# A change to a kernel

A Trainium2 kernel in raw Bass. Each change is traced through the code before it is run; then its result is given, and at the end why.

## The inputs

From the reference program:

~~~python
D_MODEL = 1024
BATCH = 1
SEQ = 256
DEPTH = 2
HEAD_DIM = 64
DIFF_HEADS = 4
DIFF_VDIM = 2 * HEAD_DIM
SB_HEADS = 8
DIFF_WIDTH = DIFF_HEADS * DIFF_VDIM
SB_WIDTH = SB_HEADS * HEAD_DIM
MIX_WIDTH = DIFF_WIDTH + SB_WIDTH
DIFF_QK = DIFF_HEADS * 2 * HEAD_DIM
SB_QK = SB_HEADS * HEAD_DIM
IN_WIDTH = 2 * DIFF_QK + DIFF_WIDTH + 2 * SB_QK + SB_WIDTH
Q_BLOCK = 128
PEER_HEADS = 8
N_KEYS = 128
N_EXPERTS = N_KEYS * N_KEYS
PEER_TOPK = 16
HALF_Q = 128
QUERY_DIM = 2 * HALF_Q
TOKEN_CHUNK = 128
DEEPNORM_ALPHA = (2.0 * DEPTH) ** 0.25
DEEPNORM_BETA = (8.0 * DEPTH) ** -0.25
LN_EPS = 1e-5
RMS_EPS = 1e-5
DH = 64
QBLK = 128
NSA_HEADS = 8
NSA_GROUPS = 2
NSA_R = NSA_HEADS // NSA_GROUPS
L_CMP = 32
D_CMP = 16
CMP_HIDDEN = 128
L_SLC = 64
N_SEL = 8
WINDOW = 512
MLA_HEADS = 4
MLA_NOPE = 64
MLA_ROPE = 32
MLA_V = 64
MLA_Q_LORA = 384
MLA_KV_LORA = 128
ROPE_THETA = 10000.0
FOX_HEADS = 4
XA_HEADS = 4
MEM_LEN = 256
D_FF = 4 * D_MODEL
T5_BUCKETS = 32
T5_MAX_DIST = 128
NEG = -1e30
def setup_inputs(seed=0):
    out = dict(first_inputs(seed))
    for name, value in second_inputs(seed + 1).items():
        if name != "x":
            out[name + "_2"] = value
    return out
def setup_inputs(seed=0):
    import zlib
    import numpy as np
    out = dict(_drawn_inputs(seed))
    spreads = {}
    factors = {'lam_q2': 3.022,
     'subln_g': 4.596,
     'cmp_pe_2': 7.113,
     'mla_q_norm_2': 8.0,
     'mla_kv_norm_2': 8.0}
    for name, (base, spread) in spreads.items():
        noise = np.random.default_rng([zlib.crc32(name.encode()), seed]).standard_normal(out[name].shape)
        drawn = base * np.exp(spread * noise) if base else spread * noise
        out[name] = __import__('jax').numpy.asarray(drawn.astype(out[name].dtype))
    for name, factor in factors.items():
        out[name] = (out[name] * factor).astype(out[name].dtype)
    return out
~~~

## The kernel

This version passes the check below. Parts that the changes do not touch are left out, as marked.

~~~python
import itertools
import math
from contextlib import ExitStack
import numpy as np
import concourse.bass as bass
from concourse import mybir
F32 = mybir.dt.float32
F32R = mybir.dt.float32r
U32 = mybir.dt.uint32
ALU = mybir.AluOpType
ACT = mybir.ActivationFunctionType
AX = mybir.AxisListType
P = 128
SEQ, D = 256, 1024
TT = SEQ // P
KC = D // P
LAYERS = 2
SLOTS = 4
TILE = 2048
NEG = -1e30
ALPHA = (2.0 * LAYERS) ** 0.25
HD = 64
A_SMALL = 0
A_PROJ = 1
# ... lines 25 to 27 left out
A_WQ = A_KEYS + 1
A_EXP = A_WQ + 8
N_EXPERTS = 16384
PAIRS = N_EXPERTS // 256
A_LN2 = A_EXP + 2 * PAIRS
A_TILES = A_LN2 + 1
B_SMALL = 0
B_PROJ = 1
# ... lines 36 to 48 left out
MLP_PAIRS = 16
B_LN3 = B_MLP + 2 * MLP_PAIRS
B_TILES = B_LN3 + 1
assert A_TILES % SLOTS == 0 and B_TILES % SLOTS == 0
ALL_TILES = LAYERS * (A_TILES + B_TILES)
BLK = 16
GATES = SEQ * P // 2
# ... lines 56 to 63 stand in the diff
                  ("strict", 384), ("negstrict", 384), ("cum", 256), ("rope", 64), ("cmpok", 30), ("bucket", 384),
                  ("eps", 3)]:
    CONST[_name] = slice(_at, _at + _n)
    _at += _n
CONST_COLS = _at
# ... lines 69 to 76 left out
class Steps:
# ... lines 78 to 80 left out
    def after(self, ins):
        self.n += 1
        ins.then_inc(self.sem, 1)
# ... lines 84 to 87 left out
def program(nc, stream, x_in, consts, table, scratch, out):
    ctx = ExitStack()
    with ctx:
# ... lines 91 to 95 left out
        xT = sb("xT", [P, KC, SEQ])
        cs = sb("cs", [P, CONST_COLS])
        tab = sb("tab", [32, 8])
# ... lines 99 to 101 left out
        arena = sb("arena", [P, ARENA])
# ... lines 103 to 113 left out
        ps = [ctx.enter_context(nc.psum_tensor(f"ps{i}", [P, 512], F32)) for i in range(8)]
# ... lines 115 to 118 left out
        def part(name, *shape, dt=F32R):
# ... lines 120 to 122 left out
        tile_h = part("tile_h", 2, TILE)
        x_h, x_l = part("x_h", KC, SEQ), part("x_l", KC, SEQ)
# ... lines 125 to 136 left out
        at = [0]
        def room(n, start=None):
            if start is not None:
                at[0] = start
            at[0] += n
            assert at[0] <= ARENA
            return arena[:, at[0] - n:at[0]]
        def slot(k):
            return ring[:, k % SLOTS, :]
        def low_of(k):
            return ring_l[:, k % SLOTS, :]
        def chunks(k):
            return slot(k).rearrange("p (c n) -> p c n", c=KC)
        slot_full = [sem(f"slot_full{s}") for s in range(SLOTS)]
        tile_done = sem("tile_done")
# ... lines 152 to 155 left out
        xt_mm, xt_ready = sem("xt_mm"), sem("xt_ready")
        dve_step = sem("dve_step")
        stored = sem("stored")
        PA, PB = A_TILES // SLOTS, B_TILES // SLOTS
        def arrived(eng, block, l, k, i=0):
            base = l * PA if block == 1 else l * PB + LAYERS * PA
            eng.wait_ge(slot_full[k % SLOTS], (base + i + (k // SLOTS + 1)) * 16)
# ... lines 163 to 165 left out
        def up_features(w, src, bank):
            for fb in range(2):
                for c in range(KC):
                    last = nc.tensor.matmul(ps[bank][:, fb * SEQ:(fb + 1) * SEQ], w[:, c, fb * P:(fb + 1) * P],
                                            src[:, c, :], start=(c == 0), stop=(c == KC - 1))
            return last
        def up_piece(kind, w, src, bank, first, last):
            for m in range(first, last):
                a, c = divmod(m, KC)
                lhs, rhs = (w[:, c, a * P:(a + 1) * P], src[:, c, :]) if kind == "features" else \
                    (src[:, c, a * P:(a + 1) * P], w[:, c, :])
                ins = nc.tensor.matmul(ps[bank][:, a * 256:a * 256 + 256], lhs, rhs, start=(c == 0), stop=(c == KC - 1))
            return ins
        def up_tokens(w, src, bank, n=256):
            for tt in range(TT):
                for c in range(KC):
                    last = nc.tensor.matmul(ps[bank][:, tt * 256:tt * 256 + n], src[:, c, tt * P:(tt + 1) * P],
                                            w[:, c, 0:n], start=(c == 0), stop=(c == KC - 1))
            return last
# ... lines 185 to 192 left out
        def down_by_tokens(tiles, first, ready=None):
            def some(tt, half, which):
                w, lhs = tiles[which]
# ... lines 196 to 235 left out
        def act_turned(act, m, tt, first, last, which=None):
            for c in range(first, last):
# ... lines 238 to 240 left out
                if which is None:
                    ins = nc.scalar.activation(to, src, ACT.Copy)
                else:
                    ins = nc.scalar.activation(to, src, ACT.Identity, bias=gb[:, which, 1, c:c + 1],
                                               scale=gb[:, which, 0, c:c + 1])
                ins.then_inc(xt_ready, 1)
        def act_norm(act, n, which, other=None):
# ... lines 248 to 405 left out
        S = room(1024).rearrange("p (u m k) -> p u m k", u=2, m=2)
# ... lines 407 to 437 left out
        proj_ev = sem("proj_ev")
        lam_sum, lam_exp = sem("lam_sum"), sem("lam_exp")
        o_copied, ms_ready, ms_root, o_scaled, ot_mm, mix_ready = (
            sem(n) for n in ("o_copied", "ms_ready", "ms_root", "o_scaled", "ot_mm", "mix_ready"))
# ... lines 442 to 449 left out
        hi_ready, lo_ready, xh_ready, xl_ready = sem("hi_ready"), sem("lo_ready"), sem("xh_ready"), sem("xl_ready")
# ... lines 451 to 459 left out
        def diff_scores(w, m, out):
            part = slice(64 * m, 64 * m + 64)
# ... lines 462 to 479 left out
        def tile_chunks(t):
            return t.rearrange("p (c n) -> p c n", c=KC)
        def pe_up(pe, k, s, g, i, j, between=None):
# ... lines 483 to 485 left out
            for fb in range(2):
                out = ps[4 + j % 2][:, fb * SEQ:(fb + 1) * SEQ]
                f = slice(fb * P, (fb + 1) * P)
                for c in range(KC):
                    nc.tensor.matmul(out, uh[:, c, f], x_h[:, c, :], start=(c == 0), stop=False)
                    nc.tensor.matmul(out, uh[:, c, f], x_l[:, c, :], start=False, stop=False)
                    ins = nc.tensor.matmul(out, ul[:, c, f], x_h[:, c, :], start=False, stop=(c == KC - 1))
# ... lines 493 to 495 left out
        def pe_up_block(pe, k, s, g, x_split):
            with pe.Fori(0, BLK // 4) as i:
                pe.wait_ge(xl_ready, x_split + 1)
                for j in range(4):
                    pe_up(pe, k, s, g, i, j)
        def pe_down_block(pe, k, s, g, first, last):
            def add(i, j, opens=False):
                pe.wait_ge(lo_ready, 2 * s + 8 * i + (2 * j + 2))
                pe.wait_ge(u_w, g + 4 * i + (j + 1))
                for b in range(2):
                    for tt in range(TT):
                        for half in range(2):
                            ins = products(j, b, tt, half, opens and b == 0)
                ins.then_inc(tile_done, 1)
            def products(j, b, tt, half, start=False, stop=False):
                t = slice(b * SEQ + tt * P, b * SEQ + (tt + 1) * P)
                wh, wl = w_hl[j % 2][:, 0, t], w_hl[j % 2][:, 1, t]
# ... lines 513 to 518 left out
            def add_last_two(i):
                pe.wait_ge(lo_ready, 2 * s + 8 * i + 6)
# ... lines 521 to 524 left out
                pe.wait_ge(lo_ready, 2 * s + 8 * i + 8)
                pe.wait_ge(u_w, g + 4 * i + 4)
                for b in range(2):
                    for half in range(2):
                        ins = products(3, b, 0, half, stop=(b == 1))
                ins.then_inc(acc_first, 1)
                for half in range(2):
                    ins = products(2, 1, 1, half)
                    if half:
                        ins.then_inc(tile_done, 1)
                    products(3, 0, 1, half)
                    ins = products(3, 1, 1, half, stop=True)
                    if half == 0:
                        ins.then_inc(acc_first, 1)
                ins.then_inc(tile_done, 1)
# ... lines 540 to 544 left out
                    add(i, j)
            if last:
# ... lines 547 to 552 stand in the diff
            for hf in range(2):
                n = slice(1024 * hf, 1024 * hf + 1024)
                nc.scalar.activation(tile_h[:, j % 2, n], slot(k + j)[:, n], ACT.Copy).then_inc(hi_ready, 1)
# ... lines 556 to 559 left out
        def act_up_block(act, block, l, k, func, between=None, split=0):
            def part(i, first):
# ... lines 562 to 572 left out
        def act_down_block(act, block, l, k, g, func, between=None):
            def part(i, first):
                for j in range(4):
# ... lines 576 to 579 left out
                    nc.scalar.activation(w_hl[j % 2][:, 0, :], hbuf[:, bass.ds(4 * i + j, 1), :].rearrange("p o n -> p (o n)"),
                                         ACT.Copy).then_inc(wh_ready, 1)
# ... lines 582 to 586 left out
        def dve_low(dve, k, s, i, j):
            for hf in range(2):
                n = slice(1024 * hf, 1024 * hf + 1024)
                dve.wait_ge(hi_ready, 2 * s + 8 * i + (2 * j + hf + 1))
                nc.vector.tensor_tensor(low_of(k + j)[:, n], slot(k + j)[:, n], tile_h[:, j % 2, n].bitcast(F32),
                                        ALU.subtract).then_inc(lo_ready, 1)
# ... lines 593 to 598 left out
        def dve_down_block(dve, k, s, g, factor, gates_built=None):
            with dve.Fori(0, BLK // 4) as i:
                if gates_built is not None:
                    dve.wait_ge(gate_ev, gates_built + 2)
                for j in range(4):
# ... lines 604 to 607 left out
                    dve_low(dve, k, s, i, j)
# ... lines 609 to 615 stand in the diff
            nc.vector.tensor_tensor(x_l[:, :, :], xT[:, :, :], x_h[:, :, :].bitcast(F32), ALU.subtract)\
                .then_inc(xl_ready, 1)
        GROUPS = SEQ // 8
        GROUPS_PER_UP = GROUPS // BLK
        def pe_block1(pe, l):
            def small_and_norm_read():
                norm_read(pe, 2 * l)
                pe.wait_ge(small_read, l + 1)
# ... lines 624 to 639 stand in the diff
                        if n >= 3:
                            pe.wait_ge(proj_ev, l * 12 + 6 + (n - 2))
                    last = up_piece("features" if n < 4 else "tokens", chunks(k), xT, (7, 2, 3)[n % 3], m, m + 1)
                    if m == 15:
# ... lines 644 to 650 stand in the diff
                bank = ps[4 + h % 4]
                if h >= 4:
                    pe.wait_ge(z_kept, l * 8 + (h - 3))
                nc.tensor.matmul(bank[:, 0:SEQ], qk[part, kk, 0:P], qk[part, q, :], start=True, stop=True)
                nc.tensor.matmul(bank[:, SEQ:SEQ + P], qk[part, kk, P:SEQ], qk[part, q, P:SEQ],
                                 start=True, stop=True).then_inc(z_mm, 1)
            def sb_sums(h):
# ... lines 658 to 660 left out
                f, bank = sb_l[:, h, :], ps[4 + h % 2]
# ... lines 662 to 665 left out
            def sb_values(h):
                pe.wait_ge(z_w, l * 8 + (h + 1))
                bank = ps[6 + h // 2 % 2]
                part = slice(64 * (h % 2), 64 * (h % 2) + 64)
# ... lines 670 to 676 left out
            def out_piece(j, first):
# ... lines 678 to 682 left out
                                            start=(j == 0 and b == 0), stop=False)
# ... lines 684 to 689 stand in the diff
                    last = nc.tensor.transpose(ps[2 + tt][:, h * P:(h + 1) * P], O[:, tt, h * P:(h + 1) * P], ident)
                last.then_inc(ot_mm, 1)
            pe.wait_ge(z_kept, l * 8 + 8)
# ... lines 693 to 698 stand in the diff
                last = out_piece(h // 4, h % 4 * 2)
                if h % 4 == 3:
                    last.then_inc(tile_done, 1)
# ... lines 702 to 710 left out
            def norm_and_keys_read():
                norm_read(pe, 2 * l + 1)
                pe.wait_ge(keys_ready, l + 1)
                pe.sem_inc(tile_done, 1)
# ... lines 715 to 725 left out
            for h in range(8):
# ... lines 727 to 729 left out
                up = up_features(chunks(A_WQ + h), xT, 4 + h % 2) if h else \
                    up_as_turned(pe, 2 * l + 1, chunks(A_WQ), 4, norm_and_keys_read)
                up.then_inc(tile_done, 1)
                if h:
# ... lines 734 to 740 stand in the diff
                pe.wait_ge(u_act, g + 4 * i + (j + 1))
                up_features(chunks(k), xT, 4 + j % 2).then_inc(tile_done, 1)
# ... lines 743 to 761 left out
            late = GROUPS // (BLK - EARLY)
            for j in range(EARLY, BLK):
# ... lines 764 to 766 left out
                for n in range(late):
                    gate_rows(base + (j - EARLY) * late, n - n % 2, n % 2)
                    for m in range(16 * n // late, 16 * (n + 1) // late):
                        fb, c = divmod(m, KC)
                        last = nc.tensor.matmul(ps[4 + j % 2][:, fb * SEQ:(fb + 1) * SEQ], w[:, c, fb * P:(fb + 1) * P],
                                                xT[:, c, :], start=(c == 0), stop=(c == KC - 1))
# ... lines 773 to 789 stand in the diff
                finished(act, 1, l, A_PROJ + j)
                src = ps[bank][:, :].rearrange("p (a n) -> p a n", a=2)
                n = j % 6
                if n < 4:
                    to = 8 * (j // 6) + 2 * n
                    scale = HD ** -0.5 if n < 2 else 1.0
                    nc.scalar.activation(qk[:, to:to + 2, :], src, ACT.Copy, scale=scale).then_inc(proj_ev, 1)
                else:
# ... lines 798 to 807 stand in the diff
            act.wait_ge(pv_mm, l * UNITS_A + UNITS_A)
            for tt in range(TT):
                nc.scalar.activation(O[:, tt, :], ps[tt][:, :], ACT.Copy).then_inc(o_copied, 1)
# ... lines 811 to 814 left out
            def sb_out(pair):
                act.wait_ge(z_pv, l * 8 + (2 * pair + 2))
                nc.scalar.activation(mixT[:, 4 + pair, :], ps[6 + pair % 2][:, 0:SEQ], ACT.Copy).then_inc(z_out, 1)
# ... lines 818 to 825 left out
            nc.scalar.activation(rs, ms, ACT.Sqrt, scale=1.0 / P, bias=cs[:, CONST["eps"]][:, 0:1]).then_inc(ms_root, 1)
            for half in range(2):
# ... lines 828 to 833 stand in the diff
                                     ps[2 + tt][:, :].rearrange("p (h q) -> p h q", h=4), ACT.Copy,
# ... lines 835 to 844 left out
            nc.scalar.activation(keys, slot(A_KEYS), ACT.Copy).then_inc(keys_ready, 1)
            act_norm(act, l * 2, 0)
            def queries_out(h):
                finished(act, 1, l, A_WQ + h)
                nc.scalar.activation(q2[:, 2 * h:2 * h + 2, :], ps[4 + h % 2][:, :].rearrange("p (a n) -> p a n", a=2),
                                     ACT.Copy).then_inc(wq_ev, 1)
            queries_out(0)
            for h in range(8):
                if h < 7:
                    queries_out(h + 1)
                act.wait_ge(key_mm, l * 8 + (h + 1))
# ... lines 856 to 862 stand in the diff
            for tt in range(TT):
                act.wait_ge(g_diff, l * TT + (tt + 1))
                nc.scalar.activation(gexp[:, tt, :, :], gexp[:, tt, :, :], ACT.Exp).then_inc(g_exp, 1)
            for j in range(EARLY - 8):
                act_apply(act, 1, l, A_EXP, 2, j, ACT.Gelu)
            for tt in range(TT):
                act.wait_ge(sel_mm, l * TT + (tt + 1))
                nc.scalar.activation(selT[:, 0:3, tt * P:(tt + 1) * P, :],
                                     ps[tt][:, 0:3 * P].rearrange("p (s t) -> p s t", s=3).unsqueeze(3)
                                     .to_broadcast([P, 3, P, 2]), ACT.Copy).then_inc(sel_ev, 1)
            def gate_out(base, n, at, b):
                act.wait_ge(hot_mm, base + n + (b + 3))
                nc.scalar.activation(arena[:, bass.ds(at, 512)], ps[6 + b][:, :], ACT.Copy).then_inc(gate_ev, 1)
            base = l * (2 * GROUPS)
            late = GROUPS // (BLK - EARLY)
# ... lines 878 to 895 left out
        def dve_block1(dve, l):
# ... lines 897 to 901 left out
            dve.wait_ge(xt_ready, 4 * KC * l + 2 * KC)
            nc.vector.tensor_copy(gb[:, 0:2, :, :].rearrange("p n s c -> p (n s c)"), small[:, A_GB:A_GB + 4 * KC])
            step.after(nc.vector.tensor_tensor(lam2.rearrange("p (a n) -> p a n", a=2), lq[:, :, 0, :], lq[:, :, 1, :],
                                               ALU.mult))
# ... lines 906 to 911 stand in the diff
            dve_units(dve, step, l * UNITS_A, diff_units, diff_scale)
            strict, negstrict = cs[:, CONST["strict"]], cs[:, CONST["negstrict"]]
# ... lines 914 to 928 left out
            dve.wait_ge(o_copied, l * TT + TT)
# ... lines 930 to 1044 left out
            carry_wait()
            base = l * (2 * GROUPS)
# ... lines 1047 to 1054 stand in the diff
            dve_up_block(dve, k + 2 * BLK, s + BLK)
            dve_down_block(dve, k + 3 * BLK, s + 2 * BLK, g + BLK, gate(2 * BLK))
# ... lines 1057 to 1067 left out
        at[0] = 0
# ... lines 1069 to 1078 left out
        assert at[0] <= shared_top - 3 * 1024
        at[0] = shared_top
        T = room(8 * 256).rearrange("p (h k) -> p h k", h=8)
        smB = room(TILE)
        sig_at = at[0]
        cT = room(4 * SEQ).rearrange("p (b n) -> p b n", b=4)
        mq = room(TT * 384).rearrange("p (t h n) -> p t h n", t=TT, h=4)
        mk = room(TT * 384).rearrange("p (t h n) -> p t h n", t=TT, h=4)
        sig = room(12 * 512, sig_at).rearrange("p (i b n) -> p i b n", i=4, b=3)
        mv2 = room(TT * 256).rearrange("p (t h n) -> p t h n", t=TT, h=4)
        mqT = room(4 * SEQ).rearrange("p (h n) -> p h n", h=4)
        mkT = room(4 * SEQ).rearrange("p (h n) -> p h n", h=4)
        lfb = room(TT * 512).rearrange("p (t h n) -> p t h n", t=TT, h=4)
        xb = room(32 * 64).rearrange("p (l s g n) -> p l s g n", l=32, s=2, g=2)
        hid = room(64).rearrange("p (s n) -> p s n", s=2)
        kcT = room(32)
        vc = room(2 * HD)
        cS = room(TT * 8 * 16).rearrange("p (t h n) -> p t h n", t=TT, h=8)
        oT = room(8 * SEQ).rearrange("p (b n) -> p b n", b=8)
        merged = room(8 * SEQ).rearrange("p (b n) -> p b n", b=8)
        late = room(3 * 1024)
        PcT = late[:, 0:TT * 1024].rearrange("p (t h q) -> p t h q", t=TT, h=8)
        xq = room(2 * SEQ).rearrange("p (b n) -> p b n", b=2)
        xk = room(2 * SEQ).rearrange("p (b n) -> p b n", b=2)
        xv = room(TT * 256).rearrange("p (t n) -> p t n", t=TT)
        xo = room(2 * SEQ).rearrange("p (b n) -> p b n", b=2)
        sq = merged[:, 0:4, :].rearrange("p (t b) n -> p t (b n)", t=TT)
        rt = room(6 * 64).rearrange("p (s h n) -> p s h n", s=6, h=4)
        rk = room(TT * 32).rearrange("p (t n) -> p t n", t=TT)
        gsig = room(TT * 24).rearrange("p (t h b) -> p t h b", t=TT, b=3)
        rms = room(4).rearrange("p (t s) -> p t s", t=TT)
        rmr = room(4).rearrange("p (t s) -> p t s", t=TT)
        fy, fa, fe, fl, flf = (room(8) for _ in range(5))
        negcum = room(8).rearrange("p (t h) -> p t h", t=TT)
        cmax, csum = (room(16).rearrange("p (t h) -> p t h", t=TT) for _ in range(2))
        bd = room(384)
        b_ev, b_rms, b_root, b_scaled, c_mm, c_ev = (
            sem(n) for n in ("b_ev", "b_rms", "b_root", "b_scaled", "c_mm", "c_ev"))
        q_mm, kv_mm, kv_ev, mla_ready, mt_mm, mt_ev = (
            sem(n) for n in ("q_mm", "kv_mm", "kv_ev", "mla_ready", "mt_mm", "mt_ev"))
# ... lines 1119 to 1124 left out
        t_mm, t_ev, t_out, t_in, t_flip, t_ready = (
            sem(n) for n in ("t_mm", "t_ev", "t_out", "t_in", "t_flip", "t_ready"))
# ... lines 1127 to 1157 left out
        def b_scores(w, m, out):
            kind, pair, qt = w["kind"], w["pair"], w["qt"]
            q = slice(qt * P, (qt + 1) * P)
            part = slice(64 * m, 64 * m + 64)
# ... lines 1162 to 1175 left out
        def b_values(w, m, pt):
            kind, pair, qt = w["kind"], w["pair"], w["qt"]
            part = slice(64 * m, 64 * m + 64)
            col = qt * P
            h = 2 * pair + m
            if kind in (1, 2):
                bank, v = pair, (lambda kt: vsw[:, kt, (kind - 1) * P + (pair // 2) * HD:][:, 0:HD])
            elif kind == "mla":
                bank, col, v = pair, col + SEQ, (lambda kt: mv2[:, kt, h, :])
            elif kind == "fox":
                bank, col, v = 2 + pair, col + SEQ, (lambda kt: fv[:, kt, h * HD:(h + 1) * HD])
            else:
                bank, v = pair, (lambda kt: xv[:, kt, h * HD:(h + 1) * HD])
# ... lines 1189 to 1198 left out
        def pe_block2(pe, l):
            norm = 2 * LAYERS + 3 * l
            def small_and_norm_read():
                norm_read(pe, norm)
                pe.wait_ge(small_read, LAYERS + l + 1)
# ... lines 1204 to 1217 stand in the diff
            pe.wait_ge(xb_ready, l + 1)
            for j in range(2):
                arrived(pe, 2, l, B_CMP + j)
# ... lines 1221 to 1225 left out
                last.then_inc(tile_done, 1)
# ... lines 1227 to 1254 left out
            for tt in range(TT):
                for h in range(8):
                    part = slice(64 * (h % 2), 64 * (h % 2) + 64)
# ... lines 1258 to 1294 left out
            for i in range(4):
# ... lines 1296 to 1306 left out
                last.then_inc(tile_done, 1)
            pe.wait_ge(br_used, l * 4 + 3)
            for j in range(2):
                arrived(pe, 2, l, B_MIX + j)
                down(slot(B_MIX + j), lambda i, tt: merged[:, 2 * j + i, tt * P:(tt + 1) * P], j == 0,
                     False).then_inc(tile_done, 1)
# ... lines 1313 to 1319 left out
            up_features(chunks(B_XK), chunks(B_MEM), 7).then_inc(tile_done, 1)
            pe_turn_x(pe, norm, [0])
            arrived(pe, 2, l, B_XV)
            up_tokens(chunks(B_XV), chunks(B_MEM), 0).then_inc(tile_done, 2)
            pe.wait_ge(x_ev, l * 3 + 1)
            pe_turn_x(pe, norm, [1])
            arrived(pe, 2, l, B_XQ)
            up_as_turned(pe, norm + 1, chunks(B_XQ), 4, lambda: norm_read(pe, norm + 1)).then_inc(tile_done, 1)
            pe.wait_ge(x_ev, l * 3 + 3)
            pe_units(pe, done_b + l * UNITS_B + len(mix_units), mem_units, b_scores, b_values)
            pe.wait_ge(xo_ev, l * 2 + 2)
# ... lines 1331 to 1341 stand in the diff
                for j in range(4):
                    pe_up(pe, B_MLP, s, g, i, j)
            pe_down_block(pe, B_MLP + BLK, s + BLK, g, True, True)
            pe_turn_x(pe, norm + 2)
        done_b = LAYERS * UNITS_A
# ... lines 1347 to 1353 stand in the diff
                nc.scalar.activation(dests[j], src, ACT.Copy, scale=HD ** -0.5 if j in (0, 1, 5) else 1.0)\
                    .then_inc(b_ev, 1)
            act.wait_ge(b_ev, l * 12 + 12)
# ... lines 1357 to 1374 left out
            nc.scalar.activation(kcT[:, 0:2 * N_CMP], ps[6][:, 0:2 * N_CMP], ACT.Copy).then_inc(kc_ev, 1)
            nc.scalar.activation(vc[0:N_CMP, :], ps[7][0:N_CMP, 0:P], ACT.Copy).then_inc(kc_ev, 1)
            for tt in range(TT):
# ... lines 1378 to 1380 left out
                nc.scalar.activation(mv2[:, tt, :, :], kv[:, :, HD:2 * HD], ACT.Copy).then_inc(kv_ev, 1)
# ... lines 1382 to 1397 left out
            def gate_out(n):
                finished(act, 2, l, B_GATE + n)
                nc.scalar.activation(sig[:, n // 3, n % 3, :], ps[7][:, :], ACT.Copy).then_inc(fill_ev, 1)
            def heads_out(b):
                act.wait_ge(pv_mm, done_b + l * UNITS_B + (20, 20, 22, 24)[b])
                nc.scalar.activation(oT[:, 2 * b:2 * b + 2, :], ps[b][:, :].rearrange("p (a n) -> p a n", a=2),
                                     ACT.Copy).then_inc(ob_ev, 1)
# ... lines 1405 to 1416 left out
            def memory_out(i):
                finished(act, 2, l, (B_XK, B_XV)[i])
                nc.scalar.activation((xk, xv)[i], ps[(7, 0)[i]][:, :].rearrange("p (a n) -> p a n", a=2),
                                     ACT.Copy).then_inc(x_ev, 1)
            act_norm(act, norm, 0, memory_out)
            finished(act, 2, l, B_XQ)
            nc.scalar.activation(xq, ps[4][:, :].rearrange("p (a n) -> p a n", a=2), ACT.Copy,
# ... lines 1424 to 1426 left out
            for b in range(2):
# ... lines 1428 to 1434 stand in the diff
        def dve_block2(dve, l):
            step = Steps(dve, dve_step, LAYERS * DVE_A, DVE_B, l)
            arrived(dve, 2, l, B_SMALL)
            dve.wait_ge(xt_ready, 6 * KC * l + (4 * LAYERS + 2) * KC)
# ... lines 1439 to 1445 stand in the diff
                    for s in range(2):
                        rows = slice(HD * s, HD * s + HD)
                        src = kvc[rows, g, 16 * part:16 * part + 16 * N_CMP].rearrange("p (n l) -> p l n", l=16)
                        pe_ = smB[rows, B_PE + 16 * part:B_PE + 16 * part + 16].unsqueeze(2)\
                            .to_broadcast([HD, 16, N_CMP])
# ... lines 1451 to 1456 stand in the diff
            nc.vector.tensor_reduce(rms[:, :, 1], sq[:, :, 384:512], AX.X, ALU.add).then_inc(b_rms, 1)
# ... lines 1458 to 1529 left out
            for i in range(4):
# ... lines 1531 to 1536 left out
                nc.vector.tensor_tensor(merged[:, 2 * i:2 * i + 2, :].rearrange("p a n -> p (a n)"), sig[:, i, 0, :],
                                        sig[:, i, 2, :], ALU.add).then_inc(br_used, 1)
            norm = 2 * LAYERS + 3 * l
# ... lines 1540 to 1547 stand in the diff
                for j in range(4):
                    dve_low(dve, B_MLP, s, i, j)
# ... lines 1550 to 1555 stand in the diff
        def _(sp):
            sp.dma_start(x[:, :, :], x_in.rearrange("(t p) n -> p t n", p=P)).then_inc(loaded, 16)
            sp.dma_start(cs[:, :], consts[:, :]).then_inc(loaded, 16)
            sp.dma_start(tab[:, :], table[:, :]).then_inc(loaded, 16)
            for s in range(SLOTS):
                sp.dma_start(slot(s), stream[s, :, :]).then_inc(slot_full[s], 16)
            with sp.Fori(1, ALL_TILES // SLOTS) as g:
                for s in range(SLOTS):
                    sp.wait_ge(tile_done, 4 * g + (s - 2))
# ... lines 1565 to 1571 left out
        def _(pool):
            pool.wait_ge(t_ev, 1)
# ... lines 1574 to 1590 stand in the diff
        def _(dve):
# ... lines 1592 to 1597 stand in the diff
            for b in range(4):
                last = nc.vector.tensor_tensor(T[:, 2 * b:2 * b + 2, :], ps[b][:, :].rearrange("p (h k) -> p h k", h=2),
# ... lines 1600 to 1602 left out
            with dve.Fori(0, LAYERS) as l:
                dve_block2(dve, l)
        @block.tensor
# ... lines 1606 to 1620 stand in the diff
                pe_block2(pe, l)
def constants():
# ... lines 1623 to 1654 left out
    bucket = np.where(n < 16, n, np.minimum(large, 31))
# ... lines 1656 to 1672 left out
def lay_out(v):
    s = np.zeros((ALL_TILES, P, TILE), np.float32)
    for l in range(LAYERS):
# ... lines 1676 to 1683 left out
        dq, dk, dv, sq, sk, sv = (w[:, 512 * i:512 * (i + 1)] for i in range(6))
# ... lines 1685 to 1706 left out
        at = np.cumsum((0,) + sizes)
# ... lines 1708 to 1745 left out
~~~

## The check

Each version is built for the chip and then run in the instruction-level simulator with its race detector on. The run must end, and the outputs must be finite and agree with the reference within bounds. A version can fail by a data race, a semaphore race, a deadlock, NaN or inf, wrong values, a read of memory that it has not written, or a refusal by the build. The simulator fills memory that was never written with NaN and refuses most reads of bytes that still belong to an earlier tile.

## Change 1, to the kernel above

~~~diff
--- before.py
+++ after.py
@@ -56,8 +56,9 @@
 BF16 = mybir.dt.bfloat16
 ARENA = GATES + BLK * 512 + 2 * TILE + 2 * KC * SEQ + 2 * (P + 4 * P // 2) * 4
 EARLY = 12
-SPLIT_A = 2 * PAIRS - BLK
-SPLIT_B = 2 * MLP_PAIRS - 1
+PROJ_A, PROJ_B = 5, 10
+SPLIT_A = PROJ_A + 2 * PAIRS - BLK
+SPLIT_B = PROJ_B + 2 * MLP_PAIRS - 1
 CONST = {}
 _at = 0
 for _name, _n in [("ident", P), ("flip", P), ("tri", P), ("ones", P), ("iota", P), ("alibi", 4 * 256), ("causal", 256),
@@ -547,6 +548,22 @@
                 for j in range(2):
                     add(BLK // 4 - 1, j)
                 add_last_two(BLK // 4 - 1)
+        def pe_project(pe, kind, k, s, j, bank):
+            pe.wait_ge(lo_ready, 2 * s + (2 * j + 2))
+            wh, wl = tile_chunks(tile_h[:, j % 2, :]), tile_chunks(low_of(k + j))
+            for a in range(2):
+                part = slice(a * P, (a + 1) * P)
+                out = ps[bank][:, a * SEQ:(a + 1) * SEQ]
+                for c in range(KC):
+                    if kind == "features":
+                        three = ((wh[:, c, part], x_h[:, c, :]), (wh[:, c, part], x_l[:, c, :]),
+                                 (wl[:, c, part], x_h[:, c, :]))
+                    else:
+                        three = ((x_h[:, c, part], wh[:, c, :]), (x_h[:, c, part], wl[:, c, :]),
+                                 (x_l[:, c, part], wh[:, c, :]))
+                    for m, (lhs, rhs) in enumerate(three):
+                        ins = nc.tensor.matmul(out, lhs, rhs, start=(c == 0 and m == 0), stop=(c == KC - 1 and m == 2))
+            return ins
         def act_high(act, block, l, k, i, j):
             arrived(act, block, l, k + j, i)
             finished(act, block, l, k + j - 2, i)
@@ -609,7 +626,7 @@
                     dve.wait_ge(wh_ready, g + 4 * i + (j + 1))
                     nc.vector.tensor_tensor(w_hl[j % 2][:, 1, :], h, w_hl[j % 2][:, 0, :].bitcast(F32), ALU.subtract)\
                         .then_inc(u_w, 1)
-        def act_split_x(act, n):
+        def act_split_x(act):
             nc.scalar.activation(x_h[:, :, :], xT[:, :, :], ACT.Copy).then_inc(xh_ready, 1)
         def dve_split_x(dve, n):
             dve.wait_ge(xh_ready, n + 1)
@@ -624,16 +641,16 @@
                 pe.sem_inc(tile_done, 1)
             arrived(pe, 1, l, A_PROJ)
             up_as_turned(pe, 2 * l, chunks(A_PROJ), 4, small_and_norm_read).then_inc(tile_done, 1)
+            pe.wait_ge(xl_ready, 2 * l + 1)
             for j in range(1, 6):
-                k = A_PROJ + j
-                arrived(pe, 1, l, k)
                 if j >= 4:
                     pe.wait_ge(proj_ev, l * 12 + (j - 3))
-                (up_features if j < 4 else up_tokens)(chunks(k), xT, 4 + j % 4).then_inc(tile_done, 1)
+                pe_project(pe, "features" if j < 4 else "tokens", A_PROJ, l * SPLIT_A - 1, j,
+                           4 + j % 4).then_inc(tile_done, 1)
             pe.wait_ge(proj_ev, l * 12 + 6)
             def proj_piece(u, part):
-                at = 12 * u + 6 * part
-                for n, m in (divmod(a, 16) for a in range(at, at + 6)):
+                at = 10 * u + 5 * part
+                for n, m in (divmod(a, 16) for a in range(at, at + 5)):
                     k = A_PROJ + 6 + n
                     if m == 0:
                         arrived(pe, 1, l, k)
@@ -644,7 +661,7 @@
                         last.then_inc(tile_done, 1)
             pe_units(pe, l * UNITS_A, diff_units, diff_scores, diff_values, proj_piece)
             pe.wait_ge(pt_ev, l * UNITS_A + UNITS_A)
-            pe.wait_ge(proj_ev, l * 12 + 12)
+            pe.wait_ge(proj_ev, l * 12 + 11)
             def sb_scores(h):
                 part = slice(64 * (h % 2), 64 * (h % 2) + 64)
                 q, kk = 8 + h // 2, 12 + h // 2
@@ -684,6 +701,9 @@
                 return last
             for h in range(8):
                 sb_scores(h)
+            arrived(pe, 1, l, A_PROJ + 11)
+            pe.wait_ge(o_copied, l * TT + 1)
+            up_tokens(chunks(A_PROJ + 11), xT, 0).then_inc(tile_done, 1)
             for tt in range(TT):
                 pe.wait_ge(o_scaled, l * TT + (tt + 1))
                 for h in range(4):
@@ -693,6 +713,7 @@
             sb_sums(0)
             sb_sums(1)
             pe.wait_ge(mix_ready, l * TT + TT)
+            pe.wait_ge(proj_ev, l * 12 + 12)
             for h in range(8):
                 if h % 4 == 0:
                     arrived(pe, 1, l, A_WO + h // 4)
@@ -734,7 +755,7 @@
                     key_scores(h - 1)
             key_scores(7)
             g = l * PAIRS
-            s = l * SPLIT_A
+            s = l * SPLIT_A + PROJ_A
             def plain_up(i, j):
                 k = A_EXP + j
                 arrived(pe, 1, l, k, i)
@@ -773,17 +794,20 @@
                 last.then_inc(tile_done, 1)
             k = A_EXP
             pe_down_block(pe, k + BLK, s, g, True, False)
-            pe_up_block(pe, k + 2 * BLK, s + BLK, g + BLK, l)
+            pe_up_block(pe, k + 2 * BLK, s + BLK, g + BLK, 2 * l + 1)
             pe_down_block(pe, k + 3 * BLK, s + 2 * BLK, g + BLK, False, False)
             with pe.Fori(0, BLK // 4) as i:
                 for j in range(4):
                     pe_up(pe, k + 4 * BLK, s + 3 * BLK, g + 2 * BLK, i, j,
                           lambda b: gate_rows(base + GROUPS, 8 * i + 2 * j, b))
             pe_down_block(pe, k + 5 * BLK, s + 4 * BLK, g + 2 * BLK, False, False)
-            pe_up_block(pe, k + 6 * BLK, s + 5 * BLK, g + 3 * BLK, l)
+            pe_up_block(pe, k + 6 * BLK, s + 5 * BLK, g + 3 * BLK, 2 * l + 1)
             pe_down_block(pe, k + 7 * BLK, s + 6 * BLK, g + 3 * BLK, False, True)
             pe_turn_x(pe, l * 2 + 1)
         def act_block1(act, l):
+            act.wait_ge(xt_ready, 4 * KC * l + 2 * KC)
+            act_split_x(act)
+            act_high(act, 1, l, A_PROJ, 0, 1)
             act.wait_ge(lam_sum, l + 1)
             nc.scalar.activation(elam, lamp, ACT.Exp).then_inc(lam_exp, 1)
             def proj_out(j, bank):
@@ -798,10 +822,12 @@
                     c = 512 * (j // 6) + (n - 4) * 256
                     nc.scalar.activation(vt[:, :, c:c + 256], src, ACT.Copy).then_inc(proj_ev, 1)
             for j in range(6):
+                if j + 2 < 6:
+                    act_high(act, 1, l, A_PROJ, 0, j + 2)
                 proj_out(j, 4 + j % 4)
             def proj_done(u):
-                for n in range(6):
-                    if (16 * n + 15) // 12 == u - 1:
+                for n in range(5):
+                    if (16 * n + 15) // 10 == u - 1:
                         proj_out(6 + n, (7, 2, 3)[n % 3])
             act_units(act, l * UNITS_A, diff_units, proj_done)
             proj_done(UNITS_A)
@@ -828,6 +854,7 @@
                 act.wait_ge(z_exp, l * 4 + (2 * half + 2))
                 e = sb_l[:, 4 * half:4 * half + 4, :]
                 nc.scalar.activation(e, e, ACT.Ln, bias=1.0).then_inc(z_log, 1)
+            proj_out(11, 0)
             for tt in range(TT):
                 act.wait_ge(ot_mm, l * TT + (tt + 1))
                 nc.scalar.activation(mixT[:, 0:4, tt * P:(tt + 1) * P],
@@ -856,7 +883,7 @@
                 nc.scalar.activation(sc[:, :, 2 * h:2 * h + 2, :],
                                      ps[6 + h % 2][:, :].rearrange("p (t s n) -> p t s n", t=TT, s=2),
                                      ACT.Copy).then_inc(key_ev, 1)
-            act_split_x(act, l)
+            act_split_x(act)
             with act.Fori(0, 2) as i:
                 for j in range(4):
                     act_apply(act, 1, l, A_EXP, i, j, ACT.Gelu)
@@ -906,6 +933,9 @@
             dve.sem_inc(small_read, 1)
             nc.vector.tensor_reduce(lamp, lam2.rearrange("p (a n) -> p a n", a=2), AX.X, ALU.add).then_inc(lam_sum, 1)
             step.after(nc.vector.tensor_scalar(smA[:, 0:1], smA[:, 0:1], smA[:, 2:3], None, ALU.mult))
+            dve_split_x(dve, 2 * l)
+            for j in range(1, 6):
+                dve_low(dve, A_PROJ, l * SPLIT_A - 1, 0, j)
             dve.wait_ge(lam_exp, l + 1)
             step.after(nc.vector.tensor_tensor(neglam, elam[:, 1:2], elam[:, 0:1], ALU.subtract))
             step.after(nc.vector.tensor_tensor(neglam, neglam, smA[:, 1:2], ALU.subtract))
@@ -1047,8 +1077,8 @@
             with dve.Fori(0, GROUPS // 2) as i:
                 for b in range(2):
                     one_hot(0, base, 2 * i, 16 * i + 8 * b, b)
-            k, g, s = A_EXP, l * PAIRS, l * SPLIT_A
-            dve_split_x(dve, l)
+            k, g, s = A_EXP, l * PAIRS, l * SPLIT_A + PROJ_A
+            dve_split_x(dve, 2 * l + 1)
             def gate(first):
                 return lambda h, i, j: gates[:, :, bass.ds(8 * i + (first + 2 * j), 2)].rearrange("p t b -> p b t")
             dve_down_block(dve, k + BLK, s, g, gate(0), base + GROUPS)
@@ -1204,14 +1234,14 @@
                 pe.sem_inc(tile_done, 1)
             arrived(pe, 2, l, B_PROJ)
             up_as_turned(pe, norm, chunks(B_PROJ), 4, small_and_norm_read).then_inc(tile_done, 1)
-            for j in range(1, 12):
-                k = B_PROJ + j
-                arrived(pe, 2, l, k)
+            pe.wait_ge(xl_ready, 2 * LAYERS + 2 * l + 1)
+            for j in range(1, 11):
                 if j >= 4:
                     pe.wait_ge(b_ev, l * 12 + (j - 3))
-                up = up_features(chunks(k), xT, 4 + j % 4) if j < 7 else \
-                    up_tokens(chunks(k), xT, 4 + j % 4, 64 if j == 11 else 256)
-                up.then_inc(tile_done, 1)
+                pe_project(pe, "features" if j < 7 else "tokens", B_PROJ, LAYERS * SPLIT_A + l * SPLIT_B - 1, j, 4 + j % 4).then_inc(tile_done, 1)
+            arrived(pe, 2, l, B_PROJ + 11)
+            pe.wait_ge(b_ev, l * 12 + 8)
+            up_tokens(chunks(B_PROJ + 11), xT, 7, 64).then_inc(tile_done, 1)
             pe.wait_ge(b_ev, l * 12 + 12)
             arrived(pe, 2, l, B_PAD)
             pe.sem_inc(tile_done, 1)
@@ -1331,11 +1361,11 @@
             arrived(pe, 2, l, B_XO)
             down_by_tokens([(slot(B_XO), lambda i, tt: xo[:, i, tt * P:(tt + 1) * P])], True)
             pe_turn_x(pe, norm + 1)
-            g, s = LAYERS * PAIRS + l * MLP_PAIRS, LAYERS * SPLIT_A + l * SPLIT_B - 1
+            g, s = LAYERS * PAIRS + l * MLP_PAIRS, LAYERS * SPLIT_A + l * SPLIT_B - 1 + PROJ_B
             arrived(pe, 2, l, B_MLP)
             pe.wait_ge(u_act, g + 1)
             up_as_turned(pe, norm + 2, chunks(B_MLP), 4, lambda: norm_read(pe, norm + 2)).then_inc(tile_done, 1)
-            pe.wait_ge(xl_ready, LAYERS + l + 1)
+            pe.wait_ge(xl_ready, 2 * LAYERS + 2 * l + 2)
             for j in range(1, 4):
                 pe_up(pe, B_MLP, s, g, 0, j)
             with pe.Fori(1, BLK // 4) as i:
@@ -1347,7 +1377,13 @@
         def act_block2(act, l):
             dests = [nq[:, 0:2, :], nq[:, 2:4, :], kvc, ks, kw, fq, fk, vsw, fv, cqkv[:, :, 0:256], cqkv[:, :, 256:512],
                      misc]
+            act.wait_ge(xt_ready, 6 * KC * l + (4 * LAYERS + 2) * KC)
+            act.wait_ge(t_flip, 1)
+            act_split_x(act)
+            act_high(act, 2, l, B_PROJ, 0, 1)
             for j in range(12):
+                if j + 2 < 11:
+                    act_high(act, 2, l, B_PROJ, 0, j + 2)
                 finished(act, 2, l, B_PROJ + j)
                 n = 64 if j == 11 else 256
                 src = ps[4 + j % 4][:, :].rearrange("p (a n) -> p a n", a=2)[:, :, 0:n]
@@ -1428,7 +1464,7 @@
                 nc.scalar.activation(xo[:, b, :], ps[b][:, 0:SEQ], ACT.Copy).then_inc(xo_ev, 1)
             act_norm(act, norm + 1, 1)
             act.wait_ge(xt_ready, 2 * KC * norm + 6 * KC)
-            act_split_x(act, LAYERS + l)
+            act_split_x(act)
             act_up_block(act, 2, l, B_MLP, ACT.Relu, split=1)
             act_down_block(act, 2, l, B_MLP + BLK, LAYERS * PAIRS + l * MLP_PAIRS, ACT.Relu)
             act_norm(act, norm + 2, 2)
@@ -1439,7 +1475,12 @@
             nc.vector.tensor_copy(gb[:, :, :, :].rearrange("p n s c -> p (n s c)"), slot(B_SMALL)[:, B_GB:B_GB + 6 * KC])
             step.after(nc.vector.tensor_copy(smB, slot(B_SMALL)))
             dve.sem_inc(small_read, 1)
+            dve_split_x(dve, 2 * LAYERS + 2 * l)
+            for j in range(1, 3):
+                dve_low(dve, B_PROJ, LAYERS * SPLIT_A + l * SPLIT_B - 1, 0, j)
             step.after(nc.vector.memset(xb.rearrange("p l s g n -> p (l s g n)"), 0.0))
+            for j in range(3, 5):
+                dve_low(dve, B_PROJ, LAYERS * SPLIT_A + l * SPLIT_B - 1, 0, j)
             dve.wait_ge(b_ev, l * 12 + 3)
             for g in range(2):
                 for part in range(2):
@@ -1451,6 +1492,8 @@
                         last = nc.vector.tensor_tensor(xb[rows, 16 * part:16 * part + 16, s, g, 0:N_CMP], src, pe_,
                                                        ALU.add)
             last.then_inc(xb_ready, 1)
+            for j in range(5, 11):
+                dve_low(dve, B_PROJ, LAYERS * SPLIT_A + l * SPLIT_B - 1, 0, j)
             dve.wait_ge(b_ev, l * 12 + 12)
             step.after(nc.vector.tensor_tensor(sq, cqkv, cqkv, ALU.mult))
             nc.vector.tensor_reduce(rms[:, :, 0], sq[:, :, 0:384], AX.X, ALU.add)
@@ -1540,8 +1583,8 @@
             dve_norm(dve, step, norm, 2, l, B_LN1, B_MIX + 3)
             dve_units(dve, step, done_b + l * UNITS_B + len(mix_units), mem_units, plain_scale)
             dve_norm(dve, step, norm + 1, 2, l, B_LN2, B_XO)
-            dve_split_x(dve, LAYERS + l)
-            g, s = LAYERS * PAIRS + l * MLP_PAIRS, LAYERS * SPLIT_A + l * SPLIT_B - 1
+            dve_split_x(dve, 2 * LAYERS + 2 * l + 1)
+            g, s = LAYERS * PAIRS + l * MLP_PAIRS, LAYERS * SPLIT_A + l * SPLIT_B - 1 + PROJ_B
             for j in range(1, 4):
                 dve_low(dve, B_MLP, s, 0, j)
             with dve.Fori(1, BLK // 4) as i:
@@ -1550,6 +1593,8 @@
             dve_down_block(dve, B_MLP + BLK, s + BLK, g, lambda h, i, j: h)
             dve_norm(dve, step, norm + 2, 2, l, B_LN3, B_LN3 - 1)
             step.close()
+        band_at = GATES + BLK * 512 + 2 * TILE
+        band_in = arena[:, band_at:band_at + TILE]
         all_norms = 2 * LAYERS + 3 * LAYERS
         block = ctx.enter_context(nc.Block())
         @block.sync
@@ -1574,17 +1619,18 @@
             pool.dma_start(scratch[:, :], bd[0:8, :]).then_inc(t_out, 16)
             pool.wait_ge(t_out, 16)
             band = bass.AP(tensor=scratch.tensor, offset=0, ap=[[1, P], [384, 8], [1, 256]])
-            pool.dma_start(merged, band).then_inc(t_in, 16)
+            pool.wait_ge(tile_done, (LAYERS - 1) * A_TILES + (A_EXP + 7 * BLK + 1))
+            pool.dma_start(band_in.rearrange("p (h k) -> p h k", h=8), band).then_inc(t_in, 16)
         @block.scalar
         def _(act):
             act.sem_inc(u_act, 2)
             act.sem_inc(gate_ev, 2)
+            act.wait_ge(t_mm, 1)
+            nc.scalar.activation(bd[0:8, :], ps[0][0:8, 0:384], ACT.Copy).then_inc(t_ev, 1)
             for tt in range(TT):
                 act_turned(act, 0, tt, 0, KC)
             with act.Fori(0, LAYERS) as l:
                 act_block1(act, l)
-            act.wait_ge(t_mm, 1)
-            nc.scalar.activation(bd[0:8, :], ps[0][0:8, 0:384], ACT.Copy).then_inc(t_ev, 1)
             with act.Fori(0, LAYERS) as l:
                 act_block2(act, l)
         @block.vector
@@ -1592,6 +1638,7 @@
             dve.wait_ge(loaded, 48)
             dve.sem_inc(ln_x, TT)
             nc.vector.tensor_copy(iota_b[:, :], iota)
+            dve.wait_ge(t_out, 16)
             with dve.Fori(0, LAYERS) as l:
                 dve_block1(dve, l)
             dve.wait_ge(t_flip, 1)
@@ -1606,15 +1653,15 @@
         def _(pe):
             pe.sem_inc(hot_mm, 2)
             pe.wait_ge(loaded, 48)
+            nc.tensor.matmul(ps[0][0:8, 0:384], tab[:, :], cs[0:32, CONST["bucket"]], start=True,
+                             stop=True).then_inc(t_mm, 1)
             pe_turn_x(pe)
             with pe.Fori(0, LAYERS) as l:
                 pe_block1(pe, l)
-            nc.tensor.matmul(ps[0][0:8, 0:384], tab[:, :], cs[0:32, CONST["bucket"]], start=True,
-                             stop=True).then_inc(t_mm, 1)
             pe.wait_ge(t_in, 16)
             for b in range(4):
                 last = nc.tensor.matmul(ps[b][:, :], cs[:, CONST["flip"]],
-                                        merged[:, 2 * b:2 * b + 2, :].rearrange("p a n -> p (a n)"), start=True,
+                                        band_in[:, 512 * b:512 * b + 512], start=True,
                                         stop=True)
             last.then_inc(t_flip, 1)
             with pe.Fori(0, LAYERS) as l:
~~~

### Trace

1. Hunks in order.
- Constants: `PROJ_A, PROJ_B = 5, 10`; `SPLIT_A` 112 -> 117, `SPLIT_B` 31 -> 41.
- New `pe_project`: reads `tile_h`, `low_of`, `x_h`, `x_l`; three products per chunk.
- `act_split_x` loses its number.
- PE block 1: tiles 1 to 5 through `pe_project`; `proj_piece` takes 5 per part; tile 11 moves to bank 0 after `sb_scores`.
- Expert code: `s` gains `PROJ_A`, `xl_ready` indices become `2 * l + 1`.
- ACT block 1: early split, `act_high`, `proj_out(11, 0)` later.
- DVE block 1: early `dve_split_x`, five `dve_low`.
- Block 2: the same for tiles 1 to 10, with the `xb` memset between lows 2 and 3; MLP offsets gain 10.
- Band: the `t_mm` matmul and `bd` move before block 1; the band DMA goes to `band_in` in the arena.

2. Do the counters agree? Each split tile gives two `hi_ready` and two `lo_ready`. Block 1, l=0: s=-1, j=1 waits `2 * s + (2 * j + 2)` = 2; j=5 waits 10. The experts start at s=5, and their first wait is 12. At l=1, s=116, j=1 waits 236-2+2... recomputed: 232+4 = 236, and layer 0 gave 234, so one tile more. Block 2, l=0: s=233, j=1 waits 470 after 468; j=10 waits 488. MLP s=243, j=1 waits 490. `SPLIT_B` = 10+31 = 41. Counts close.

3. `xl_ready`: n runs 0,1,2,3 in block 1 and 4,5,6,7 in block 2. PE waits 1 and 2, 3 and 4, then `2 * LAYERS + 2 * l + 1` = 5 and +2 = 6. They agree.

4. Can block 1's start deadlock? ACT's `act_high` for tile 1 waits for A_SMALL's `tile_done`, which PE gives after `small_read`; DVE gives that before any wait on a split. ACT then waits `lam_sum`, which DVE issues before `dve_split_x`. In the loop, j=0 splits tile 2 after tile 0 is finished; j=3 splits tile 5 after tile 3. PE's tile 4 wants `proj_ev` 1 and tile 5 wants 2, both given by then. No cycle.

5. Are `tile_h` and `ring_l` reused safely among themselves? `act_high` waits `finished(... k + j - 2 ...)`, the last user of `tile_h[:, j % 2]`. That also covers the `ring_l` slot, four tiles old. PE no longer waits for arrival, but it reads only the two halves, ordered by `lo_ready`; `tile_done` follows both reads of the ring slot. Closed.

6. Proj pieces: 5 tiles x 16 = 80 products, 10 per unit, so 8 units. ACT's `(16 * n + 15) // 10` gives 1, 3, 4, 6, 7, so the last is taken by `proj_done(8)`. `proj_ev` reaches 6+5 = 11, as PE's wait says. Tile 11 uses bank 0 after `o_copied >= l * TT + 1`, the copy of `ps[0]`; its eviction gives `proj_ev` 12 before `out_piece`. Closed.

7. `ps[0]` and `bd`: the bucket matmul now precedes `pe_turn_x`. Could a turn overwrite bank 0 before ACT reads it? In block 2, XV goes to bank 0 and turn [1] follows after only `x_ev` 1, bank 7's eviction, so turns do not use bank 0. ACT reads bank 0 before its first turned copies. DVE waits `t_out` before block 1. Closed.

8. Where is `band_in`? `GATES` = 256*128/2 = 16384; `BLK * 512` = 8192; `2 * TILE` = 4096. `band_at` = 28672, width 2048. `ARENA`'s next term is `2 * KC * SEQ`, the size of `x_h` and `x_l`, and the first parts named are `tile_h` (4096) then `x_h`, `x_l`. ACT waits `t_flip` before writing `x_h` in block 2. These agree on `tile_h` at 24576 to 28672, `x_h` at 28672, `x_l` at 30720. The body of `part` is left out. The DMA waits `tile_done` through tile `A_EXP + 7 * BLK - 1` of the last layer, after the last up block, when `x_h` is dead. The flips read it after `t_in`. The band access closes.

9. With these operands in the arena, they are now live during projections. Which temporaries of block 2 are written in that time? Destinations are laid from column 0: `nq` 1024; `kvc`, `ks`, `kw`, `fq`, `fk`, `vsw`, `fv` 512 each = 3584; `cqkv` 1024; `misc` 128. Sum 5760. These ten names fit the ten left-out lines 1069 to 1078. `assert at[0] <= shared_top - 3 * 1024` makes `shared_top` at least 8832.

10. From `shared_top`: `T` to 2048, `smB` to 4096, `sig` 4096 to 10240, `mv2` 10752, `mqT` 11776, `mkT` 12800, `lfb` 13824, `xb` (32*64) 15872. So `xb` ends at column 24704 or later. Continuing to `bd`, the total is 26536, so the arena limit 35840 puts `shared_top` at most 9304 and the end of `xb` at most 25176. In all that range `xb` covers at least columns 24576 to 24703, the first 128 columns of `tile_h[:, 0, :]`.

11. Is the overlap ordered? DVE block 2 does `dve_low` for j = 1, 2, then `step.after(nc.vector.memset(xb...` . Low 2 waited `hi_ready` for tile 2, whose high half ACT wrote in `tile_h[:, 0, :]`. PE's tile 2 waits only `lo_ready` (472 at l=0) and then reads `wh` from those columns. The memset follows low 2 on DVE with no printed wait for tile 2's `tile_done`. PE's read and DVE's write run on different engines, and the Trainium skill's overview says engines are parallel and synchronise only by semaphores. Nothing orders the two.

12. Is there a second clash? The fill of `xb` waits `b_ev >= l * 12 + 3`, with part 1 writing rows l = 16 to 31, which include the overlap. ACT's `act_high` for tile 4 comes at loop j=2, before that tile's projection is finished, and low 4 precedes the fill; PE reads tile 4 meanwhile, since `b_ev` 3 says only tile 2 is evicted. `act_high` for tile 6 then writes the same columns before PE has read the final `xb`. So `xb` would also be spoilt for the compression.

13. Do `x_h` and `x_l` meet other writes then? `sq` lies in `merged`, but waits `b_ev` 12, after every projection. Closed.

14. `finished` waits in block 2 give no cycle: the fill needs `b_ev` 3, tiles 0 to 2, whose lows come before it; lows 5 to 10 follow it. ACT goes on to tile 4's split without the fill.

15. The weighing: counts, banks and the band transfer close. The `xb` memset against PE's read of `tile_h[:, 0, :]` is unordered on every schedule, given the arena layout inferred in step 8, and is met in the first pass of block 2. Spoilt values would follow, but the race detector should stop first. The forecast is a data race; the doubt left is the unprinted body of `part`.

Verdict before the run: it fails with a data race (chance of passing: 24 in 100).

### Result

The version failed with a data race.

~~~text
RaceCondition: Single-core race (core 0)
WRITE(arena) without proper synchronization with prior op READ(tile_h_50) which is DVE instruction #2473, but this WRITE is only synchronized with DVE instructions through #2469.
Prior Instruction I-5231 : DVE TensorTensor wait:S[hi_ready]>=R[DVE_tmp_5228] out=[dt.float32r@ring_l_49_set+6144:[[8192, 128], [1, 1024]]] in=[dt.float32@ring_set+6144:[[8192, 128], [1, 1024]], dt.float32@tile_h_50_set:[[4096, 128], [1, 1024]]] op=AluOpType.subtract  update:S[lo_ready]++1
Current Instruction I-5236 : DVE Memset out=[dt.float32@arena_set+23040:[[35840, 128], [1, 2048]]] mode=Const constant=0  update:S[dve_step]++1
~~~

## Trying a fix

Step 11 found it, and step 12 its twin in the fill. I-5236 clears `xb`, columns 23040 to 25087; I-5231 is low 2's first half, reading `tile_h[:, 0, :]`. The reported reader is DVE itself, beside step 11's PE. Clear and fill must follow all projections: `b_ev` 12.

~~~diff
--- before.py
+++ after.py
@@ -1477,10 +1477,8 @@
             dve.sem_inc(small_read, 1)
             dve_split_x(dve, 2 * LAYERS + 2 * l)
-            for j in range(1, 3):
+            for j in range(1, 11):
                 dve_low(dve, B_PROJ, LAYERS * SPLIT_A + l * SPLIT_B - 1, 0, j)
+            dve.wait_ge(b_ev, l * 12 + 12)
             step.after(nc.vector.memset(xb.rearrange("p l s g n -> p (l s g n)"), 0.0))
-            for j in range(3, 5):
-                dve_low(dve, B_PROJ, LAYERS * SPLIT_A + l * SPLIT_B - 1, 0, j)
-            dve.wait_ge(b_ev, l * 12 + 3)
             for g in range(2):
                 for part in range(2):
@@ -1493,7 +1491,4 @@
                                                        ALU.add)
             last.then_inc(xb_ready, 1)
-            for j in range(5, 11):
-                dve_low(dve, B_PROJ, LAYERS * SPLIT_A + l * SPLIT_B - 1, 0, j)
-            dve.wait_ge(b_ev, l * 12 + 12)
             step.after(nc.vector.tensor_tensor(sq, cqkv, cqkv, ALU.mult))
             nc.vector.tensor_reduce(rms[:, :, 0], sq[:, :, 0:384], AX.X, ALU.add)
~~~

`lo_ready` to PE, `tile_done` to ACT and `b_ev` 12 back to DVE put every read of `tile_h` before the clear and the fill. All ten lows stay in order, and the number of `step.after` calls is unchanged. PE wants `xb_ready` only after its own `b_ev` 12, so no cycle appears. What remains is a hidden clash in left-out block 2 lines or a value error; passing is likely. Chance of passing: 80 in 100.

The patched version passed the check.

The run confirms the forecast for the check; the patched version was not run on a chip. The patch cures the fault, clear and fill alike. It gives up the overlap of clearing and filling `xb` with the split projections. "must follow all projections" is too strong: tile 11 goes through `up_tokens` and reads no `tile_h`, so `b_ev >= l * 12 + 11` already covers the last reader, tile 10.

## Why change 1 failed

The rule comes from the message: the checker wants a later Vector write synchronised with an earlier Vector read of the same bytes, and program order on the engine does not count. Before the change the memset stood at the same columns, but the block 2 projections read ring tiles and `xT` and used no `tile_h`; the new lows beside it took that protection away.

On a chip. This kernel was not run on a chip.

The trace in hindsight. The forecast was right. Steps 10 and 11 decided it and hold: they place the end of `xb` over `tile_h[:, 0, :]` and find no wait for tile 2's `tile_done` before the memset. The message names another reader than step 11: the DVE low of tile 2, not PE's product. PE's pair crosses engines and is unordered in the printed code as well, but was not reported; the patched version orders both.

Steps 8 to 10 rested on the left-out body of `part` and an inferred `shared_top`. The message's 23040 gives `shared_top` = 23040 - 13824 = 9216, inside the bracket 8832 to 9304. That the message pairs this write with a read of `tile_h` confirms the overlap; the exact start of `tile_h`, column 24576, stays inferred. Step 7's claim about the turn banks stays an inference.

Step 12's second fault follows from the same overlap: with `tile_h` at column 24576, as step 8 infers, it begins at `xb` row l = 24, inside part 1 of the fill. The patched version does not have it, since the fill too comes after the wait for `b_ev`.

To carry over, for the check. When a change makes a scratch region live in a phase where it was idle, add up every overlaid arena name written in that phase, and check each overlapping write, of the region as of the names laid over it, against all earlier accesses and for values that are still to be read. For the check, count a Vector write after a Vector read among them, since this checker wants a wait there too.
